# A change to a kernel

A Trainium2 kernel in raw Bass. Each change is traced through the code before it is run; then its result is given, and at the end why.

## The inputs

From the reference program:

~~~python
D_MODEL = 1024
BATCH = 1
SEQ = 512
DEPTH = 1
CHUNK = 64
Q_BLOCK = 128
HEAD_DIM = 64
H_FOX = 8
H_CHK = 8
W_FOX = H_FOX * HEAD_DIM
W_CHK = H_CHK * HEAD_DIM
LEFT_CHUNKS = 8
MAX_REL = 128
N_REL = 2 * MAX_REL + 1
N_BRANCH = 2
D_FF = 4 * D_MODEL
EPS = 1e-6
NEG = -1e30
N_IN = 3 * W_FOX + H_FOX + 3 * W_CHK + N_BRANCH * D_MODEL
SPLITS = tuple(np.cumsum([W_FOX, W_FOX, W_FOX, H_FOX, W_CHK, W_CHK, W_CHK]).tolist())
DEPTH_2 = 2
N_EVEN = (DEPTH_2 + 1) // 2
N_ODD = DEPTH_2 // 2
DN_ALPHA = (2.0 * DEPTH_2) ** 0.25
DN_BETA = (8.0 * DEPTH_2) ** -0.25
LN_EPS = 1e-5
RMS_EPS = 1e-6
GLA_HEADS = 4
GLA_DK = 64
GLA_DV = 128
GLA_GATE_RANK = 16
GLA_TAU = 16.0
GLA_QK = GLA_HEADS * GLA_DK
GLA_V = GLA_HEADS * GLA_DV
GLA_SPLITS = (GLA_QK, GLA_QK, GLA_V, GLA_V, GLA_GATE_RANK)
GLA_IN = sum(GLA_SPLITS)
GLA_OFFSETS = tuple(int(o) for o in np.cumsum(GLA_SPLITS)[:-1])
RW_HEADS = 8
RW_N = 64
RW_W = RW_HEADS * RW_N
RW_DECAY_RANK = 64
RW_A_RANK = 64
RW_GATE_RANK = 160
def setup_inputs(seed=0):
    out = dict(first_inputs(seed))
    for name, value in second_inputs(seed + 1).items():
        if name != "x":
            out[name + "_2"] = value
    return out
def setup_inputs(seed=0):
    import zlib
    import numpy as np
    out = dict(_drawn_inputs(seed))
    spreads = {}
    factors = {'norm1': 7.732,
     'norm2': 3.188,
     'gla_gate_b_2': 7.721,
     'gla_norm_g_2': 8.0,
     'rwkv_w2_2': 2.979,
     'rwkv_a0_2': 8.0,
     'rwkv_k_k_2': 8.0,
     'rwkv_k_a_2': 8.0,
     'rwkv_r_k_2': 3.261,
     'rwkv_ln_g_2': 8.0,
     'rwkv_ln_b_2': 8.0,
     'mla_q_norm_g_2': 8.0,
     'mla_w_q_b_2': 3.131,
     'mla_kv_norm_g_2': 8.0}
    for name, (base, spread) in spreads.items():
        noise = np.random.default_rng([zlib.crc32(name.encode()), seed]).standard_normal(out[name].shape)
        drawn = base * np.exp(spread * noise) if base else spread * noise
        out[name] = __import__('jax').numpy.asarray(drawn.astype(out[name].dtype))
    for name, factor in factors.items():
        out[name] = (out[name] * factor).astype(out[name].dtype)
    return out
~~~

## The kernel

This version passes the check below. Parts that the changes do not touch are left out, as marked.

~~~python
import math
from contextlib import ExitStack
import numpy as np
import concourse.bass as bass
from concourse import mybir
F32 = mybir.dt.float32
F32R = mybir.dt.float32r
BF16 = mybir.dt.bfloat16
I32 = mybir.dt.int32
ACT = mybir.ActivationFunctionType
ALU = mybir.AluOpType
AX = mybir.AxisListType
P = 128
T = 512
D = 1024
KD = D // P
NT = T // P
HD = 64
C32 = 32
NCH = T // C32
# ... lines 21 to 24 left out
DN_ALPHA = 4.0 ** 0.25
# ... lines 26 to 28 left out
    def __init__(self, sem):
        self.sem, self.base = sem, 0
    def at(self, n):
        return self.sem, n + self.base
class Chain:
    def __init__(self, eng, signal, before=0):
        self.eng, self.counter, self.before, self.n = eng, signal, before, 0
# ... lines 36 to 39 left out
class Core:
    def __init__(self, nc, ctx):
        self.nc, self.ctx, self.counters, self.stage_no = nc, ctx, {}, 0
    def sb(self, ctx, name, shape, dtype=F32, side="left"):
        return ctx.enter_context(self.nc.sbuf_tensor(f"{name}_{self.stage_no}", shape, dtype, side=side))
    def alias(self, name, shape, dtype, at):
        return self.nc.alloc_sbuf_tensor_at(f"{name}_{self.stage_no}", shape, dtype, offset=at)
    def ps(self, ctx, name, shape):
        return ctx.enter_context(self.nc.psum_tensor(f"{name}_{self.stage_no}", shape, F32))
    def sig(self, name):
        if name not in self.counters:
            self.counters[name] = Signal(self.ctx.enter_context(self.nc.semaphore(name)))
        return self.counters[name]
# ... lines 53 to 64 left out
def constants(core, A):
    nc, ctx = core.nc, core.ctx
    core.x = core.sb(ctx, "x", [P, KD, T])
    core.ident = core.sb(ctx, "ident", [P, P])
    core.ident16 = core.sb(ctx, "ident16", [P, P], BF16)
    core.ones = core.sb(ctx, "ones", [P, 32])
    core.mean_ones = core.sb(ctx, "mean_ones", [P, P])
    core.head_ones = core.sb(ctx, "head_ones", [P, P])
    core.centre = core.sb(ctx, "centre", [P, P])
    core.head_ident = core.sb(ctx, "head_ident", [P, HD])
    core.causal_mask = core.sb(ctx, "causal_mask", [P, P], BF16)
    core.chunk_mask = core.sb(ctx, "chunk_mask", [P, P], BF16)
    core.tri = core.sb(ctx, "tri", [P, 3, P])
    core.in_chunk = core.sb(ctx, "in_chunk", [P, CPT, HD])
    core.scan_keep = core.sb(ctx, "scan_keep", [P, T])
    core.pick_pair_head = core.sb(ctx, "pick_pair_head", [P, 4, P])
    core.of_own_half = core.sb(ctx, "of_own_half", [P, 2, HD])
# ... lines 82 to 88 left out
    for layer in range(2):
# ... lines 90 to 92 left out
    places, at = [], 0
    for name, src in vectors:
# ... lines 95 to 99 left out
    core.places, core.row_tiles = places, -(-at // P)
    core.vec = core.sb(ctx, "vec", [P, core.row_tiles * P])
    core.v = {name: core.vec[:, at:at + n] for name, _, at, n in places}
# ... lines 103 to 132 left out
    for n, (base, step) in enumerate([(-1, 1), (0, 1), (-1, -1)]):
# ... lines 134 to 137 left out
    for n, src in enumerate((core.tri[:, 0, :], core.tri[:, 2, :])):
        chain.link(e.tensor_tensor(core.of_own_half[:, n, :], src[:, 0:HD], src[:, HD:P], ALU.add))
def activations(core, ctx):
    core.AH = core.sb(ctx, "act_hi", [P, KD, T], F32R)
    core.AL = core.sb(ctx, "act_lo", [P, KD, T], F32R)
class Span:
    def __init__(self, signal, n):
        self.sem, self.before = signal.sem, signal.base
        signal.base += n
    def at(self, n):
        return self.sem, n + self.before
class Part:
    def __init__(self, g, kt, tiles, pieces, width):
        self.g, self.kt, self.tiles, self.pieces, self.width, self.n = g, kt, tiles, pieces, width, kt * tiles * width
        assert self.n <= KD * P
class Weights:
    LOADS = 3
    def __init__(self, core, ctx):
        self.parts, self.arrivals, self.issued = [], [0] * self.LOADS, 0
        self.raw = [core.sb(ctx, f"w32_{n}", [P, KD * P]) for n in range(self.LOADS)]
        self.landed = [core.sig(f"w_landed{n}") for n in range(self.LOADS)]
        self.hi, self.lo, self.used = core.sig("w_hi_ready"), core.sig("w_lo_ready"), core.sig("w_used")
    def add(self, kt, tiles, pieces, width=P):
# ... lines 161 to 169 left out
        for k0, kt, at, width, src in part.pieces:
# ... lines 171 to 182 left out
class Job:
    def __init__(self, weights, name, tiles, kt, pieces, group=1):
        self.name, self.tiles, self.kt, self.group = name, tiles, kt, group
        self.parts = [weights.add(kt, min(group, tiles - u), pieces(u)) for u in range(0, tiles, group)]
    def bind(self, operand, ready, epilogue):
        self.operand, self.ready, self.epilogue = operand, ready, epilogue
# ... lines 189 to 193 left out
        last = u % self.group == self.group - 1 or u == self.tiles - 1
        return self.part(u) if k == self.kt - 1 and last else None
    def factors(self, g, s, k):
        (w_hi, w_lo), at = g.split_of(self.part(s.u)), (s.u % self.group * self.kt + k) * P
        hi, lo = (x[:, s.cols] for x in self.operand(s, k))
        return (w_hi[:, at:at + P], hi), (w_hi[:, at:at + P], lo), (w_lo[:, at:at + P], hi)
class TokenJob(Job):
    def __init__(self, weights, name, kt, pieces, together=1):
        self.name, self.tiles, self.kt, self.group, self.together = name, NT, kt, NT, together
        self.parts = [weights.add(2, 1, pieces(k), T) for k in range(0, kt, 2)]
# ... lines 204 to 207 left out
    def factors(self, g, s, k):
        w_hi, w_lo = (w[:, k % 2 * T:k % 2 * T + T] for w in g.split_of(self.parts[k // 2]))
        hi, lo = (x[:, s.u * P:(s.u + 1) * P] for x in self.operand(s, k))
# ... lines 211 to 214 left out
WHOLE = slice(0, T)
HALVES = (slice(0, T // 2), slice(T // 2, T))
EDGE = 4
class Sub:
    def __init__(self, job, u, cols, group=1):
        self.job, self.u, self.cols, self.group = job, u, cols, group
        self.starts = [job.starts(u, k) if cols.start == 0 else None for k in range(job.kt)]
# ... lines 222 to 228 stand in the diff
        on_boundary(core, ctx, "w_gap", 512)
        self.w_hi = [core.sb(ctx, f"w_hi{r}", [P, KD * P], F32R) for r in range(self.SLOTS)]
        self.w_lo = [core.sb(ctx, f"w_lo{r}", [P, KD * P], F32R) for r in range(self.SLOTS)]
        self.first, self.end = jobs[0].parts[0].g, jobs[-1].parts[-1].g + 1
        self.subs = []
        tiles = [(j, u) for j in jobs for u in range(j.tiles)]
        starts = {j.name: next(n for n, tile in enumerate(tiles) if tile[0] is j) for j in jobs}
        starts["end"] = len(tiles)
        self.edges = {}
        n = 0
        while n < len(tiles):
            behind = next((name for name in norms if starts[name] == n + EDGE), None)
            ahead = next((name for name in norms if starts[name] == n), None)
            if behind or ahead:
                self.edges[behind or ahead, "tail" if behind else "head"] = len(self.subs)
                for h in range(2):
                    for i in range(EDGE):
                        group = 1 if behind else (EDGE, 2)[h] if i == 0 else 0 if i < (EDGE, 2)[h] else 1
                        self.subs.append(Sub(*tiles[n + i], HALVES[h], group))
# ... lines 248 to 254 stand in the diff
        self.bank = bank or [core.ps(ctx, f"acc{r}", [P, T]) for r in range(self.BANKS)]
# ... lines 256 to 262 stand in the diff
            found[s.job, s.u, s.cols.start, s.cols.stop] = s
            s.partner = found.get((s.job, s.u - 1, s.cols.start, s.cols.stop))
# ... lines 265 to 282 left out
    def start_of(self, job):
        return next(s.n for s in self.subs if s.job is job)
    def last_sub(self, job, u):
        return [s for s in self.subs if s.job is job and s.u == u][-1]
# ... lines 287 to 290 left out
    def dve_of(self, s):
        return self.dve.at(s.dves)
    def dve_through(self, e, n):
        if n >= 0 and self.subs[n].dves:
            e.wait_ge(*self.dve.at(self.subs[n].dves))
# ... lines 296 to 304 left out
    def replaced(self):
        parts = self.weights.parts
        return [(p, parts[p.g - self.SLOTS]) for p in parts[self.first + max(self.SLOTS, self.given):self.end]]
    def first_parts(self):
# ... lines 309 to 322 left out
    def multiply(self, e, group, between):
        w = self.weights
        kt = group[0].job.kt
# ... lines 326 to 342 left out
    def run(self, *hooks):
# ... lines 344 to 438 left out
    def __init__(self, dst, func=None, scale=1.0):
        self.dst, self.func, self.scale = dst, func or ACT.Copy, scale
# ... lines 441 to 457 left out
    def __init__(self, dst, share, shift, first=0):
        self.dst, self.share, self.shift, self.shifted = dst, share, shift, shift.shifted
        self.rest = shift.rest[:, first:first + share.shape[1]]
# ... lines 461 to 471 left out
    def __init__(self, core, ctx, shares, shifted):
        self.shares, self.shifted = shares, shifted
        self.rest = core.sb(ctx, "shift_rest", [P, sum(share.shape[1] for share in shares)])
        self.made = Span(core.sig("shift_made"), 1 + len(shares))
    def wait(self, e):
        e.wait_ge(*self.made.at(1 + len(self.shares)))
# ... lines 478 to 487 left out
    def __init__(self, core, alpha=1.0, x_ready=always):
        self.x, self.alpha, self.x_ready = core.x, alpha, x_ready
# ... lines 490 to 499 left out
    def __init__(self, r, y, high, low):
        self.r, self.y, self.high, self.low = r, y, high, low
# ... lines 502 to 521 left out
    def __init__(self, gate, y, high, low):
        self.gate, self.y, self.high, self.low = gate, y, high, low
# ... lines 524 to 548 left out
    def __init__(self, gates, y, high, low, gates_ready):
        self.gates, self.y, self.high, self.low, self.gates_ready = gates, y, high, low, gates_ready
# ... lines 551 to 573 left out
    def __init__(self, core, src, high, low, after=(-1,) * KD):
        self.src, self.high, self.low, self.after = src, high, low, after
        self.hi, self.lo = Span(core.sig("lead_hi"), len(after)), Span(core.sig("lead_lo"), len(after))
    def scalar_after(self, e, n):
        for k, after in enumerate(self.after):
# ... lines 579 to 581 left out
        for k, after in enumerate(self.after):
# ... lines 583 to 586 left out
    def wait(self, e, k):
        e.wait_ge(*self.lo.at(k + 1))
class Through(Hook):
    def __init__(self, core, tile, func, after):
        self.tile, self.func, self.after = tile, func, after
        self.done = Span(core.sig("through"), len(after))
    def scalar_after(self, e, n):
        for k, after in enumerate(self.after):
            if after == n:
                e.activation(self.tile(k), self.tile(k), self.func).then_inc(self.done.sem, 1)
    def wait(self, e):
        e.wait_ge(*self.done.at(len(self.after)))
class Square:
    def __init__(self, k, cols, h, after, before):
        self.k, self.cols, self.h, self.after, self.before = k, cols, h, after, before
class Norm(Hook):
    RING, LATE_SQUARES = T * 4, False
    def __init__(self, core, src, n, squares, high=None, low=None, in_place=True, g=None, b=None, eps=0.0, features=D,
                 spans=HALVES, level=(-1, -1), root=(0, 0), scale=(-1, -1), ready=None, readers=(), lane=0, free=None, free_bank=None):
        self.core, self.src, self.n, self.high, self.low, self.in_place = core, src, n, high, low, in_place
        self.g, self.b, self.eps, self.features, self.spans, self.ready = g, b, eps, features, spans, ready
        self.squares, self.level_after, self.root_before = squares, level, root
        self.scale_after = [[(after, 0, n)] if isinstance(after, int) else after for after in scale]
        self.readers, self.lane, self.free, self.free_bank = readers, lane, free, free_bank
# ... lines 611 to 619 left out
        split, odd = high is not None, n // 2
        self.hi, self.lo = Span(core.sig("norm_hi"), split * H * n), Span(core.sig("norm_lo"), split * H * (n - odd))
        self.lo_pool = Span(core.sig("norm_lo_pool"), split * H * odd)
        place = 0
# ... lines 624 to 641 left out
        bank, at = (self.core.stat_bank[h], T // 2) if self.H == 2 else (self.core.stat_bank[1], 0)
# ... lines 643 to 647 left out
    def out(self, h, k):
        if self.in_place:
            return self.src(k)[:, self.spans[h]]
        return self.core.norm_y[:, (h * self.n + k) % 4, 0:self.width]
# ... lines 652 to 682 left out
    def wait(self, e, s, k):
        for h, reader in enumerate(self.readers):
            if s.n == reader:
                e.wait_ge(*self.lo_at(h, k))
    def level(self, e, h):
        e.wait_ge(*self.summed.at(self.last_of[h] + 1))
        sums, level, at = self.sums_of(h), self.stat_of(h, 0), h * self.quarter
# ... lines 690 to 755 left out
    def __init__(self, core, mean=(0, 0), centre=(-1, -1), **kinds):
        n = KD
        super().__init__(core, lambda k: core.x[:, k, :], n, **kinds)
        self.mean_before, self.centre_after = mean, centre
        self.totals = [EDGE - 1 + EDGE - 1, EDGE - 1 + 2 * (EDGE - 1)]
        self.totalled, self.placed = Span(core.sig("norm_total"), self.totals[1]), Span(core.sig("norm_placed"), 2 * n)
        self.meant, self.centred = Span(core.sig("norm_mean"), 2), Span(core.sig("norm_centred"), 2 * n)
# ... lines 763 to 799 left out
    def wait_placed(self, e):
        e.wait_ge(*self.placed.at(2 * self.n))
# ... lines 802 to 823 left out
def norm_space(core, ctx, layer_norms=True, at=None, bank=None):
# ... lines 825 to 830 left out
    core.norm_squares = buffer("norm_squares", [P, Norm.RING])
    core.norm_stat = buffer("norm_stat", [P, 2, 3, P])
    if layer_norms:
        core.norm_total = buffer("norm_total", [P, T])
    else:
        core.norm_y = buffer("norm_y", [P, 4, T // 2])
    core.stat_bank = bank or [core.ps(ctx, f"norm_bank{n}", [P, T]) for n in range(2)]
def tile_of(x, at=0):
    return lambda k: x[:, at + k, :]
def operand_of(high, low, at=0):
    return lambda s, k: (high[:, at + k, :], low[:, at + k, :])
def behind(core, gemm, name, before, **kinds):
    tail = gemm.edges[name, "tail"]
    head = gemm.edges.get((name, "head"), len(gemm.subs))
# ... lines 845 to 849 left out
def rms_between(core, g, name, before, g_vec, in_place):
    tail, head, a, b, kinds = behind(core, g, name, before, g=g_vec, in_place=in_place, eps=1e-6)
# ... lines 852 to 856 left out
def ln_between(core, g, name, before, layer, half):
    tail, head, a, b, kinds = behind(core, g, name, before, g=core.v[f"ln_g{layer}{half}"],
# ... lines 859 to 864 left out
class Start(Hook):
# ... lines 866 to 885 left out
    def wait(self, e, s, k):
        if s.n == 0:
            e.wait_ge(*self.lo.at(k + 1))
# ... lines 889 to 891 left out
    def sync_first(self, e):
        core, weights = self.core, self.core.weights
# ... lines 894 to 987 left out
    def low(self, e, k):
        e.wait_ge(*self.hi.at(k + 1))
        e.scalar_tensor_tensor(out=self.core.AL[:, k, :], in0=self.bank[k][:, :], scalar=self.g[:, k:k + 1],
                               in1=self.core.AH[:, k, :].bitcast(F32), op0=ALU.mult, op1=ALU.subtract).then_inc(self.lo.sem, 1)
    def scalar_after(self, e, n):
        if n == -1:
# ... lines 994 to 1000 left out
            for k in range(KD):
                e.wait_ge(*self.normed.at(k + 1))
                e.activation(self.core.AH[:, k, :], self.bank[k][:, :], ACT.Identity, scale=self.g[:, k:k + 1])\
                 .then_inc(self.hi.sem, 1)
        if n == 2:
            e.wait_ge(*self.turned_rows.at(1))
            e.activation(self.core.vec[:, :], self.bank[7][:, 0:self.core.row_tiles * P], ACT.Copy).then_inc(self.kept_rows.sem, 1)
    def roots(self, e, t):
# ... lines 1009 to 1011 left out
        e.activation(self.junk[:, :], self.x_tok[:, t, :], ACT.Square, accum_out=self.sums[:, t:t + 1]).then_inc(self.squared.sem, 1)
        e.wait_ge(*self.squared.at(t + 1))
        e.activation(self.root[:, t:t + 1], self.sums[:, t:t + 1], ACT.Sqrt, scale=1.0 / D, bias=self.eps[:, 0:1])\
# ... lines 1015 to 1027 stand in the diff
        self.scored, self.maxed, self.exped, self.inverted, self.scaled, self.turned_p, self.ready_p = (
            Span(core.sig(f"a_{s}"), self.UNITS) for s in units)
# ... lines 1030 to 1036 left out
    def pair_ending(self, m, late):
        r, rest = divmod(m - late - 7, 8)
        return r if rest == 0 and 0 <= r < self.PAIRS else None
    def scores(self, e, n, units):
# ... lines 1041 to 1044 left out
        for m in range(n, n + units):
            head, i, keys = self.unit(m)
            e.matmul(self.score[m % 2][:, 0:keys], self.queries(head)[:, P * i:P * i + P], self.keys(head)[:, 0:keys],
                     start=True, stop=False)
        for m in range(n, n + units):
            head, i, keys = self.unit(m)
            self.bias(e, self.score[m % 2], head, keys).then_inc(self.scored.sem, 1)
# ... lines 1052 to 1060 left out
    def multiply(self, e, n):
        i, r = self.unit(n)[1], n // 8
        e.wait_ge(*self.ready_p.at(n + 1))
        if n % 8 == 1 and r >= 2:
            e.wait_ge(*self.kept.at(r - 1))
        elif n % 8 == 1 and self.before:
            e.wait_ge(*self.before.kept.at(self.before.PAIRS - 1 + r))
# ... lines 1068 to 1071 left out
        last.then_inc(self.multiplied.sem, 1)
# ... lines 1073 to 1083 left out
    def vector(self, e, a, b):
        for m in self.steps_in(a, b):
# ... lines 1086 to 1090 left out
                                negate=True).then_inc(self.maxed.sem, 1)
            if 0 <= m - self.SCALE < self.UNITS:
# ... lines 1093 to 1100 stand in the diff
        e.reciprocal(inverse, self.sums[:, n % 4:n % 4 + 1]).then_inc(self.inverted.sem, 1)
# ... lines 1102 to 1104 left out
    def scalar(self, e, a, b):
        for m in self.steps_in(a, b):
            n = m - self.TURN
            if 0 <= n < self.UNITS:
                width = (self.unit(n)[1] + 1) * P
                e.wait_ge(*self.turned_p.at(n + 1))
                if n >= 3:
                    e.wait_ge(*self.multiplied.at((n - 3) // 2 + 1))
                e.activation(self.probs_T[:, n % 3, 0:width], self.turned[n % 2][:, 0:width], ACT.Copy)\
                 .then_inc(self.ready_p.sem, 1)
            if m < self.UNITS:
                keys = self.unit(m)[2]
                e.wait_ge(*self.maxed.at(m + 1))
                if m >= 3:
                    e.wait_ge(*self.turned_p.at(m - 2))
# ... lines 1120 to 1125 stand in the diff
    else:
        probs, probs_T = (core.alias(name, [P, 3, T], F32, at + n * 3 * T * 4) for n, name in enumerate(("probs", "probs_T")))
# ... lines 1128 to 1133 stand in the diff
        self.H, self.core, self.fa, self.qs, self.ks, self.forget_bias = H, core, fa, qs, ks, forget_bias
        self.bias = core.sb(ctx, "forget_bias", [H, 1])
# ... lines 1136 to 1141 left out
    def place(self, g, n):
        self.g, self.n = g, n
    def wait(self, e):
        e.wait_ge(*self.row.at(16))
        e.wait_ge(*self.ones.at(1))
    def vector_after(self, e, n):
        z, steps = self.z[:, :], self.steps
        if n == self.n:
            e.wait_ge(*self.loaded.at(16))
            e.wait_ge(*self.g.act_of(self.g.subs[n]))
            e.memset(self.one[:, :], 1.0)
            e.tensor_scalar(z, self.fa[0:self.H, :], self.bias[:, 0:1], None, ALU.add).then_inc(steps.sem, 1)
            e.wait_ge(*steps.at(1))
            e.scalar_tensor_tensor(out=self.mag[:, :], in0=z, scalar=-1.0, in1=z, op0=ALU.mult, op1=ALU.max)\
             .then_inc(steps.sem, 1)
        if n == self.n + 2:
            e.wait_ge(*self.exps.at(2))
            e.scalar_tensor_tensor(out=self.log_f[:, :], in0=z, scalar=0.0, in1=self.soft[:, :], op0=ALU.min,
                                   op1=ALU.subtract).then_inc(steps.sem, 1)
            e.wait_ge(*steps.at(3))
            e.tensor_tensor_scan(self.cum[:, :], self.one[:, :], self.log_f[:, :], 0.0, ALU.mult, ALU.add)\
             .then_inc(steps.sem, 1)
            e.wait_ge(*steps.at(4))
            e.tensor_scalar(self.cum[:, :], self.cum[:, :], -1.0, None, ALU.mult).then_inc(steps.sem, 1)
# ... lines 1166 to 1179 left out
class Relative(Hook):
    def __init__(self, core, ctx, rel_bias, scratch, near, window):
        H = 8
        self.H, self.core, self.rel_bias, self.scratch, self.near, self.window = H, core, rel_bias, scratch, near, window
        self.ext, self.far = core.sb(ctx, "rel_extended", [H, EXTENDED]), core.sb(ctx, "rel_far", [P, H])
        self.loaded, self.extended = Span(core.sig("rel_loaded"), 16), Span(core.sig("rel_extended"), 1)
        self.stored, self.windows = Span(core.sig("rel_stored"), 16), Span(core.sig("rel_windows"), 32)
        self.made = Span(core.sig("rel_made"), 2)
    def wait(self, e):
        e.wait_ge(*self.made.at(2))
# ... lines 1190 to 1209 left out
class Rope(Hook):
# ... lines 1211 to 1231 left out
    def wait(self, e, n):
        e.wait_ge(*self.tiles[n][6][2].at(16 * len(self.tiles[n][4])))
# ... lines 1234 to 1240 left out
    def place(self, e, n):
        x, _, _, _, places, _, (_, turned, placed) = self.tiles[n]
        e.wait_ge(*turned.at(3))
        for rows, dst in places:
            e.dma_start(dst, x[rows, :]).then_inc(placed.sem, 16)
# ... lines 1246 to 1261 left out
    def gpsimd(self, e):
        self.place(e, 0)
        self.swap(e, 1)
        x, places, placed = self.again
# ... lines 1266 to 1272 left out
    def vector_after(self, e, n):
        step = n - self.first
# ... lines 1275 to 1322 left out
class RopeLoad(Hook):
    def __init__(self, rope, free):
        self.rope, self.free = rope, free
    def gpsimd(self, e):
        e.wait_ge(*self.free)
        self.rope.load(e)
class RopeFirst(Hook):
    def __init__(self, rope):
        self.rope = rope
    def gpsimd(self, e):
        self.rope.swap(e, 0)
class Results:
    def __init__(self, signal, names):
        self.counter, self.names = signal, list(names)
        self.index = {name: n + 1 for n, name in enumerate(self.names)}
        assert len(self.index) == len(self.names)
        self.marked = 0
# ... lines 1340 to 1343 left out
    def at(self, name, it=0, ahead=0):
        return self.counter.at(it * len(self.names) + (ahead * len(self.names) + self.index[name]))
# ... lines 1346 to 1348 left out
    def __init__(self, signal, names):
        super().__init__(signal, len(names))
        self.index, self.marked = {name: n + 1 for n, name in enumerate(names)}, 0
# ... lines 1352 to 1355 left out
    def of(self, name):
        return self.at(self.index[name])
# ... lines 1358 to 1394 left out
    def ready(self, free, norm, low_rank, keys, values, gates):
        self.free, self.norm, self.low_rank_there, self.keys_there = free, norm, low_rank, keys
        self.values_there, self.gates_there = values, gates
# ... lines 1398 to 1632 left out
    def __init__(self, core, ctx, A, at):
        self.core, self.end = core, at + 3 * T * 4
        self.warm, self.warmed = core.sb(ctx, "rw_warm", [P, 1]), Span(core.sig("rwp_warmed"), 1)
        self.wa, self.g2 = (core.alias(s, [P, T], F32, at + n * T * 4) for n, s in enumerate(("rw_wa", "rw_g2")))
        self.g2_tail = core.alias("rw_g2_tail", [32, T], F32, at + 2 * T * 4)
        self.sources = A["rwkv_w2_2"][0], A["rwkv_a2_2"][0], A["rwkv_g2_2"][0]
        self.loaded = Span(core.sig("rwp_loaded"), 64)
# ... lines 1640 to 2321 left out
    def low(self, e, t):
        cols = slice(t * P, (t + 1) * P)
        e.wait_ge(*self.act.of(f"hi{t}"))
        self.dve.mark(e.tensor_tensor(self.core.AL[:, 4:8, cols], self.o[:, 4:8, cols], self.core.AH[:, 4:8, cols].bitcast(F32),
                                      ALU.subtract), f"lo{t}")
# ... lines 2327 to 2394 left out
    def high(self, e, t):
        cols = slice(t * P, (t + 1) * P)
        e.wait_ge(*self.dve.of(f"out{t}"))
        self.act.mark(e.activation(self.core.AH[:, 4:8, cols], self.o[:, 4:8, cols], ACT.Copy), f"hi{t}")
# ... lines 2399 to 2438 left out
    def __init__(self, states, alpha):
        super().__init__(lambda u: states.early[:, u % 2, :], scale=1.0 / alpha)
        self.states = states
# ... lines 2442 to 2449 left out
def plan(core, A):
    w, jobs = core.weights, core.jobs
# ... lines 2452 to 2483 left out
    odd = A["mla_w_in_2"][0]
# ... lines 2485 to 2516 left out
def first_attentions(core, ctx, A, scratch, o, o_at, wide, wide_at):
# ... lines 2518 to 2556 left out
    def causal(e, s, head, keys):
# ... lines 2558 to 2569 left out
def mix_and_ffn(core, ctx, A, o, o_at, wide, wide_at):
# ... lines 2571 to 2574 left out
    hid_hi, hid_lo = (core.sb(ctx, f"hid_{s}", [P, KD, T], F32R) for s in ("hi", "lo"))
# ... lines 2576 to 2578 left out
    lead = Lead(core, tile_of(o), tile_of(hid_hi), tile_of(hid_lo), [k // 2 - 1 for k in range(KD)])
# ... lines 2580 to 2583 left out
    def hidden_ready(up):
        def ready(e, s, k):
            if s.n == g.start_of(s.job):
                e.wait_ge(*g.dve_of(g.last_sub(up, k)))
        return ready
    def mixed_ready(e, s, k):
        if s.u == 0:
            e.wait_ge(*g.dve_of(g.last_sub(J["branch"], 2 * k + 1)))
    J["last_gates"].bind(act, always, Keep(tile_of(wide, 12), ACT.Sigmoid))
    J["branch"].bind(lambda s, k: (hid_hi[:, 4 * (s.u % 2) + k, :], hid_lo[:, 4 * (s.u % 2) + k, :]), branch_ready,
                     GatedSum(wide, y, tile_of(core.AH), tile_of(core.AL), sigmoids.wait))
    J["mix"].bind(act, mixed_ready, Residual(core))
    for c in range(4):
        J[f"up{c}"].bind(act, lambda e, s, k: norm2.wait(e, s, k), ReluSquared(r, y, tile_of(hid_hi), tile_of(hid_lo)))
# ... lines 2598 to 2603 left out
    def normed(e, s, k):
        final.wait(e, s, k)
# ... lines 2606 to 2621 left out
    core.low_rank.last = len(g.subs) - 1
    core.low_rank.free = gla.dve.of(f"yb{NT - 1}")
# ... lines 2624 to 2638 stand in the diff
            self.names.append(up)
            J[up].bind(act, lambda e, s, k: self.first_norm.wait(e, s, k),
# ... lines 2641 to 2648 left out
            J[down].bind(operand_of(hid_hi, hid_lo), self.hidden_ready(J[up]), Residual(core, 1.0 if c else DN_ALPHA, always if c else self.x_ready))
# ... lines 2650 to 2658 stand in the diff
                e.wait_ge(*self.g.dve_of(self.g.last_sub(up, 2 * k + 1)))
        return ready
    def norms(self, g, behind_ffn):
        J, layer = self.core.jobs, self.layer
        self.g = g
# ... lines 2664 to 2670 stand in the diff
    norm_at = core.wide_at + KD * size
    bank = [core.ps(ctx, f"bank{n}", [P, T]) for n in range(8)]
    norm_space(core, ctx, at=norm_at, bank=bank[6:8])
    hid_at = nc.sbuf_base
# ... lines 2675 to 2681 stand in the diff
    early = core.alias("early", [P, 2, T], F32, tmp_at)
    states = States(core, o, wide[:, 0:4, :], decay, [wide[:, 8:12, :], G_second], [wide[:, 4:8, :], rate], gate, wide[:, 12, :],
# ... lines 2684 to 2687 left out
    values_at = core.wide_at
    v = core.alias("mla_v", [P, NT, 2 * T], F32, values_at)
    k_pe = core.alias("mla_k_pe", [P, T], F32, norm_at + 7 * size)
    qr, swapped = (core.alias(f"mla_{s}", [P, 2, T], F32, act_at + (n * KD + 6) * size) for n, s in
# ... lines 2692 to 2699 stand in the diff
        q_norm.wait(e, s, k)
    for name, epilogue in (("kv", Keep(tile_of(o, 6))), ("k_pe", Keep(lambda u: k_pe)), ("q", Keep(tile_of(o)))):
# ... lines 2702 to 2705 left out
    for quad in range(4):
        J[f"kn{quad}"].bind(operand_of(kv_hi, kv_lo), always, KeepHeads(lambda h, quad=quad: ks[:, quad % 2, h, :]))
        J[f"qr{quad}"].bind(act, q_normed, Keep(lambda u, quad=quad: qr[:, quad % 2, :]))
# ... lines 2709 to 2718 stand in the diff
                   level=(head + 6,), root=(head + 9,), scale=(head + 8,), readers=(v0,),
                   ready=lambda k, h: J["kv"].epilogue.there(g, g.sub_of(J["kv"], k, 1)))
    there = [g.last_sub(J["q"], k).n for k in range(6)]
    q_norm = Norm(core, tile_of(o), 6, [Square(k, WHOLE, 0, there[k], there[k] + 1.5) for k in range(6)],
                  tile_of(core.AH), tile_of(core.AL), g=core.v["q_g"], eps=1e-6, features=MLA_Q, spans=(WHOLE,),
# ... lines 2724 to 2729 stand in the diff
             [(slice(HD, HD + ROPE), ks[HD:HD + ROPE, 0, h, :]) for h in range(4)], scale)
    rope.add_again(k_pe[:, :], [(slice(HD, HD + ROPE), ks[HD:HD + ROPE, 1, h, :]) for h in range(4)])
# ... lines 2732 to 2735 left out
    def ready(e, n):
        if n % 16 == 0:
            e.wait_ge(*g.act_of(g.last_sub(J[f"qn{n // 16}"], 1)))
            if n == 0:
                rope.wait(e, 0)
            elif n == 16:
                rope.wait_again(e)
            rope.wait(e, n // 16 + 1)
    def causal(e, s, head, keys):
# ... lines 2745 to 2747 left out
    places = []
    for quad in range(1, 4):
# ... lines 2750 to 2760 stand in the diff
        left = behind + (i + 0.5) / n * total
# ... lines 2762 to 2767 left out
class TokenResidual(Epilogue):
    ACT_TAKES = (0, 0)
    def __init__(self, token_end, half):
        self.token_end, self.half = token_end, half
    def scalar(self, e, g, s):
        return
    def vector(self, e, g, s):
        x = self.token_end.rows(s.u, self.half)
        e.wait_ge(*g.finished(s))
# ... lines 2777 to 2787 stand in the diff
        self.turned, self.kept = Span(core.sig("end_turned"), 2 * NT), Span(core.sig("end_kept"), 2 * NT)
        self.counted, self.gathered = Span(core.sig("end_counted"), 2 * NT), Span(core.sig("end_gathered"), NT)
# ... lines 2790 to 2802 stand in the diff
        for n in range(2 * NT):
            if a <= self.turn_at + n < b:
                t, half = divmod(n, 2)
                if n == 0:
                    e.wait_ge(*self.g.dve_of(self.g.last_sub(self.before, KD - 1)))
                if n >= 2:
                    e.wait_ge(*self.kept.at(n - 1))
# ... lines 2810 to 2813 left out
    def scalar_after(self, e, m):
        n = m - self.turn_at
        if 0 <= n < 2 * NT:
            e.wait_ge(*self.turned.at(n + 1))
            e.activation(self.rows(*divmod(n, 2)), self.bank[n % 2][:, :], ACT.Copy).then_inc(self.kept.sem, 1)
# ... lines 2819 to 2829 left out
    def count(self, e, t, half):
        e.wait_ge(*self.g.dve_of(self.subs[t][half]))
# ... lines 2832 to 2852 left out
    def sync_last(self, e):
        for t in range(NT):
            for half in range(2):
# ... lines 2856 to 2871 stand in the diff
        wide, wide_at = core.sb(core.free_wide, "wide", [P, 2 * KD, T], side="right"), core.nc.sbuf_top
# ... lines 2873 to 2886 left out
        rwkv_chunks_stage(core, rw, decay, rate, gate, o, 4, [rw[:, 8:12, :], G_second], [rw[:, 4:8, :], rate], at)
# ... lines 2888 to 2898 stand in the diff
        scratch = nc.dram_tensor("rel_scratch", (8, EXTENDED), F32, kind="Internal").ap()
# ... lines 2900 to 2921 left out
~~~

## The check

Each version is built for the chip and then run in the instruction-level simulator with its race detector on. The run must end, and the outputs must be finite and agree with the reference within bounds. A version can fail by a data race, a semaphore race, a deadlock, NaN or inf, wrong values, a read of memory that it has not written, or a refusal by the build. The simulator fills memory that was never written with NaN and refuses most reads of bytes that still belong to an earlier tile.

## Change 1, to the kernel above

~~~diff
--- before.py
+++ after.py
@@ -222,7 +222,8 @@
         self.ends = [job.ends(u, k) if cols.stop == T else None for k in range(job.kt)]
 class Gemm:
     BANKS, FEW = 6, 2
-    def __init__(self, core, ctx, jobs, norms=(), first_parts=9, slots=5, few_banks=None, bank=None, given=0, few_first=None):
+    def __init__(self, core, ctx, jobs, norms=(), first_parts=9, slots=5, few_banks=None, bank=None, given=0, few_first=None,
+                 pair=None):
         self.core, self.ctx, self.weights, self.jobs, self.early = core, ctx, core.weights, jobs, first_parts
         self.given = given
         self.SLOTS = slots
@@ -248,7 +249,7 @@
                 n += EDGE
             else:
                 j, u = tiles[n]
-                together = j.together if isinstance(j, TokenJob) else 1
+                together = j.together if isinstance(j, TokenJob) else 2 if (j, u) == (pair, 0) else 1
                 for i in range(together):
                     self.subs.append(Sub(j, u + i, WHOLE, 0 if i else together))
                 n += together
@@ -256,7 +257,7 @@
         few, before = False, {}
         partial, made, made_act, acts, dves, found = 0, 0, 0, 0, 0, {}
         for n, s in enumerate(self.subs):
-            few = few or s.job is few_banks
+            few = (few or s.job is few_banks) and not (s.job is pair and s.u == 2)
             b = n % (self.FEW if few else States.ROOM if s.job is few_first else self.BANKS)
             s.n, s.acc, s.before = n, self.bank[b][:, s.cols], before.get(b)
             before[b] = s
@@ -1015,13 +1016,14 @@
          .then_inc(self.rooted.sem, 1)
 class PairAttention(Hook):
     SCALE, TURN, VALUES, OUT = 1, 2, 3, 4
-    def __init__(self, core, bank, places, queries, keys, values, out, bias, ready, before=None, apart=False):
+    def __init__(self, core, bank, places, queries, keys, values, out, bias, ready, before=None, apart=False,
+                 split=None):
         self.core, self.UNITS = core, len(places)
         self.PAIRS = self.UNITS // 8
         last, step = places[-1], places[-1] - places[-2]
         self.places = list(places) + [last + step * (n + 1) for n in range(self.OUT + 1)]
         self.queries, self.keys, self.values, self.out, self.bias, self.ready = queries, keys, values, out, bias, ready
-        self.before, self.apart = before, apart
+        self.before, self.apart, self.split = before, apart, split
         self.score, self.turned, self.o_bank = bank[0:2], bank[2:4], bank[4:6]
         self.probs, self.probs_T, self.neg_max, self.sums, self.inverse = core.pair_attention_space
         units = ("scored", "maxed", "exped", "inverted", "scaled", "turned_p", "ready_p")
@@ -1093,8 +1095,13 @@
                 self.scale(e, m - self.SCALE)
             r = self.pair_ending(m, self.OUT)
             if r is not None:
-                e.wait_ge(*self.multiplied.at(4 * (r + 1)))
-                e.tensor_copy(self.out(r), self.o_bank[r % 2][:, :]).then_inc(self.kept.sem, 1)
+                if self.split and r in self.split.DIRECT:
+                    self.split.low_of_bank(e, r, self.o_bank[r % 2])
+                else:
+                    e.wait_ge(*self.multiplied.at(4 * (r + 1)))
+                    e.tensor_copy(self.out(r), self.o_bank[r % 2][:, :]).then_inc(self.kept.sem, 1)
+            if self.split:
+                self.split.vector_step(e, m)
     def scale(self, e, n):
         keys, inverse = self.unit(n)[2], self.inverse[:, n % 4:n % 4 + 1]
         e.wait_ge(*self.exped.at(n + 1))
@@ -1120,6 +1127,12 @@
                 e.activation(self.probs[:, m % 3, 0:keys], self.score[m % 2][:, 0:keys], ACT.Exp,
                              bias=self.neg_max[:, m % 4:m % 4 + 1],
                              accum_out=self.sums[:, m % 4:m % 4 + 1]).then_inc(self.exped.sem, 1)
+            if self.split:
+                r = self.pair_ending(m, self.OUT)
+                if r in self.split.DIRECT:
+                    e.wait_ge(*self.multiplied.at(4 * (r + 1)))
+                    self.split.high_of_bank(e, r, self.o_bank[r % 2])
+                self.split.scalar_step(e, m)
 def pair_attention_space(core, ctx, at=None):
     if at is None:
         probs, probs_T = core.sb(ctx, "probs", [P, 3, T]), core.sb(ctx, "probs_T", [P, 3, T])
@@ -1128,6 +1141,31 @@
     core.pair_attention_space = (probs, probs_T,
                                  core.sb(ctx, "neg_max", [P, 4]), core.sb(ctx, "exp_sums", [P, 4]),
                                  core.sb(ctx, "inverse_sums", [P, 4]))
+class MixSplit:
+    DIRECT = (6, 7)
+    def __init__(self, core, src, high, low, steps, free):
+        self.src, self.high, self.low, self.steps, self.free = src, high, low, steps, free
+        self.hi, self.lo = Span(core.sig("split_hi"), KD), Span(core.sig("split_lo"), KD)
+    def scalar_step(self, e, m):
+        for k, step in enumerate(self.steps):
+            if m == step:
+                if k == 0:
+                    e.wait_ge(*self.free)
+                e.wait_ge(*self.attention.kept.at(k + 1))
+                e.activation(self.high(k), self.src(k), ACT.Copy).then_inc(self.hi.sem, 1)
+    def vector_step(self, e, m):
+        for k, step in enumerate(self.steps):
+            if m == step:
+                e.wait_ge(*self.hi.at(k + 1))
+                e.tensor_tensor(self.low(k), self.src(k), self.high(k).bitcast(F32), ALU.subtract).then_inc(self.lo.sem, 1)
+    def high_of_bank(self, e, r, bank):
+        e.activation(self.high(r), bank[:, :], ACT.Copy).then_inc(self.hi.sem, 1)
+    def low_of_bank(self, e, r, bank):
+        e.wait_ge(*self.hi.at(r + 1))
+        e.tensor_tensor(self.low(r), bank[:, :], self.high(r).bitcast(F32), ALU.subtract).then_inc(self.lo.sem, 1)
+    def ready(self, e, s, k):
+        if s.u == 0:
+            e.wait_ge(*self.lo.at(k + 1))
 class Forget(Hook):
     def __init__(self, core, ctx, fa, scratch_at, forget_bias, qs, ks):
         H = 8
@@ -2624,15 +2662,12 @@
     g.run(lead, sigmoids, norm2, final, shift, gla, core.low_rank)
     core.stage_no += 1
 class SwigluFfn:
-    def __init__(self, core, ctx, layer, o, hid_hi, hid_lo, mixed=None, token_end=None):
+    def __init__(self, core, layer, tmp, hid_hi, hid_lo, mixed, token_end=None):
         J = core.jobs
         self.core, self.layer = core, layer
-        r, y = (core.sb(ctx, f"tmp_{s}", [P, 2, T]) for s in "ry")
+        r, y = tmp
         act = operand_of(core.AH, core.AL)
-        if mixed is None:
-            self.lead = Lead(core, tile_of(o), tile_of(core.AH), tile_of(core.AL))
-            J[f"mix{layer}"].bind(act, self.mix_ready, Residual(core, DN_ALPHA))
-        self.names = mixed or [f"mix{layer}"]
+        self.names = mixed
         self.mix = J[self.names[-1]]
         for c in range(len(CHUNKS)):
             up, down = f"up{layer}{c}", f"down{layer}{c}"
@@ -2650,9 +2685,6 @@
     def x_ready(self, e, s, k):
         if s.u == 0:
             self.first_norm.wait_placed(e)
-    def mix_ready(self, e, s, k):
-        if s.u == 0:
-            self.lead.wait(e, k)
     def hidden_ready(self, up):
         def ready(e, s, k):
             if s.n == self.g.start_of(s.job):
@@ -2664,7 +2696,7 @@
         self.first_norm = ln_between(self.core, g, f"up{layer}0", self.mix, layer, 0)
         if behind_ffn:
             self.second_norm = ln_between(self.core, g, behind_ffn, J[self.names[-1]], layer, 1)
-def even_out_to_mla(core, ctx, A, o):
+def even_out_to_end(core, ctx, A, o, out):
     J, nc, size = core.jobs, core.nc, T * 4
     act_at = nc.sbuf_base
     activations(core, ctx)
@@ -2675,7 +2707,8 @@
     hid_hi, hid_lo = (core.sb(ctx, f"hid_{s}", [P, KD, T], F32R) for s in ("hi", "lo"))
     qs, ks = (core.alias(f"mla_{s}", [P, 2, 4, T], F32, hid_at + n * KD * size) for n, s in enumerate("qk"))
     tmp_at = nc.sbuf_base
-    ffn = SwigluFfn(core, ctx, 0, o, hid_hi, hid_lo, ["mix0a", "mix0b"])
+    tmp = [core.sb(ctx, f"tmp_{s}", [P, 2, T]) for s in "ry"]
+    ffn = SwigluFfn(core, 0, tmp, hid_hi, hid_lo, ["mix0a", "mix0b"])
     wide = core.wide
     assert core.recurrent_at == hid_at
     decay, rate, gate, G_second = core.recurrent
@@ -2692,8 +2725,13 @@
                    enumerate(("qr", "swapped")))
     pair_attention_space(core, ctx, norm_at)
     act = operand_of(core.AH, core.AL)
+    end = TokenEnd(core, ctx, A, out, values_at, norm_at + 4 * size)
+    odd = SwigluFfn(core, 1, tmp, hid_hi, hid_lo, ["mix1"], token_end=end)
     def normed(e, s, k):
         ffn.second_norm.wait(e, s, k)
+    def x_placed(e, s, k):
+        if s.u == 0:
+            ffn.second_norm.wait_placed(e)
     def kv_normed(e, s, k):
         kv_norm.wait(e, s, k)
     def q_normed(e, s, k):
@@ -2709,10 +2747,13 @@
         J[f"qn{quad}"].bind(act, always, KeepHeads(lambda h, quad=quad: qs[:, quad % 2, h, :], scale=scale))
     names = ffn.names + ["kv", "k_pe", "q"]
     names += [f"{s}{quad}" for quad in range(4) for s in (("v",) if quad < 2 else ()) + ("kn", "qr", "qn")]
-    g = Gemm(core, ctx, [J[name] for name in names], norms=("up00", "kv"), few_banks=J["v1"], bank=bank, given=8,
-             few_first=J["mix0a"])
+    split = MixSplit(core, tile_of(o), tile_of(core.AH), tile_of(core.AL), SPLIT_STEPS, core.weights.used.at(J["qn3"].parts[-1].g + 1))
+    J["mix1"].bind(act, split.ready, Residual(core, DN_ALPHA, x_placed))
+    g = Gemm(core, ctx, [J[name] for name in names + odd.names], norms=("up00", "kv", "up10"), few_banks=J["v1"], bank=bank, given=8,
+             few_first=J["mix0a"], pair=J["mix1"])
     states.g = g
     ffn.norms(g, "kv")
+    end.place(g, core.stat_bank, J["down11"], J["up12"], (J["last0"], J["last1"]), g.dve_of(g.last_sub(J["up10"], 11)))
     head, v0 = g.edges["kv", "head"], g.start_of(J["v0"])
     kv_norm = Norm(core, tile_of(o, 6), 2, [Square(k, WHOLE, 0, head + 4 + k, head + 7) for k in range(2)],
                    tile_of(kv_hi), tile_of(kv_lo), g=core.v["kv_g"], eps=1e-6, features=MLA_KV, spans=(WHOLE,),
@@ -2724,6 +2765,7 @@
                   level=(v0 - 1,), root=(v0 + 3,), scale=(v0 + 2,), readers=(g.start_of(J["qr0"]),), lane=1,
                   free=kv_norm.summed.at(2), free_bank=kv_norm.inverted.at(1),
                   ready=lambda k, h: J["q"].epilogue.there(g, g.sub_of(J["q"], k, 1)))
+    odd.norms(g, None)
     rope = Rope(core, ctx, A, values_at, g.start_of(J["up00"]) + 9)
     last_q = g.last_sub(J["q"], 5)
     rope.add(k_pe[:, :], swapped[:, 1, :], g.act_of(last_q), v0 + 3,
@@ -2750,11 +2792,15 @@
         first = g.start_of(J[f"kn{quad}"])
         span = [(first + n, t) for n, t in enumerate((1.4, 1.4, 4.1, 4.1, 4.1))]
         places += places_over(span, 16, 1.4)
-    places += [len(g.subs) + n / 16 for n in range(16)]
+    places += [g.start_of(J["mix1"]) + place for place in MIX_PLACES]
     mla = PairAttention(core, bank[2:8], places, of_quad(qs), of_quad(ks),
-                        lambda kt, head: v[:, kt, HD * head:HD * head + HD], tile_of(o), causal, ready)
-    g.run(states, RopeLoad(rope, states.dve.of("lo3")), ffn.first_norm, ffn.second_norm, kv_norm, RopeFirst(rope), q_norm, rope, mla)
+                        lambda kt, head: v[:, kt, HD * head:HD * head + HD], tile_of(o), causal, ready, split=split)
+    split.attention = mla
+    g.run(states, RopeLoad(rope, states.dve.of("lo3")), ffn.first_norm, ffn.second_norm, kv_norm, RopeFirst(rope), q_norm, rope, mla,
+          odd.first_norm, end)
     core.stage_no += 1
+SPLIT_STEPS = (48, 49, 50, 51, 52, 54)
+MIX_PLACES = [0.1 * n + 0.03 for n in range(16)]
 def places_over(span, n, behind):
     total, found = sum(t for _, t in span) - behind, []
     for i in range(n):
@@ -2777,11 +2823,11 @@
         e.wait_ge(*self.token_end.kept.at(2 * s.u + self.half + 1))
         e.tensor_tensor(x, x, s.acc, ALU.add).then_inc(g.dve.sem, 1)
 class TokenEnd(Hook):
-    def __init__(self, core, ctx, A, out):
+    def __init__(self, core, ctx, A, out, x_at, rows_at):
         self.core, self.out = core, out[0].rearrange("(t p) d -> t p d", p=P)
         self.sources = A["ln_g_2"][1, 1], A["ln_b_2"][1, 1]
-        self.x = core.sb(ctx, "x_tok", [P, NT, D])
-        self.g_rows, self.b_rows = core.sb(ctx, "end_g", [P, D]), core.sb(ctx, "end_b", [P, D])
+        self.x = core.alias("end_x", [P, NT, D], F32, x_at)
+        self.g_rows, self.b_rows = (core.alias(f"end_{s}", [P, D], F32, rows_at + n * D * 4) for n, s in enumerate("gb"))
         self.stats, self.moments = core.sb(ctx, "end_stats", [P, NT, 2, 6]), core.sb(ctx, "end_moments", [P, NT, 2])
         self.level, self.inverse, self.root = (core.sb(ctx, f"end_{s}", [P, NT]) for s in ("level", "inverse", "root"))
         self.loaded, self.stored = Span(core.sig("end_loaded"), 32), Span(core.sig("end_stored"), 16 * 2 * NT)
@@ -2790,13 +2836,14 @@
         self.levelled, self.inverted = Span(core.sig("end_levelled"), NT), Span(core.sig("end_inverted"), NT)
         self.rooted = Span(core.sig("end_rooted"), NT)
         self.centred, self.done = Span(core.sig("end_centred"), 2 * NT), Span(core.sig("end_done"), 2 * NT)
-    def place(self, g, bank, before, beside, last):
-        self.g, self.bank, self.before = g, bank, before
+    def place(self, g, bank, before, beside, last, rows_free):
+        self.g, self.bank, self.before, self.rows_free = g, bank, before, rows_free
         self.turn_at = g.start_of(beside) + 2
         self.subs = [[g.last_sub(job, t) for job in last] for t in range(NT)]
     def rows(self, t, half):
         return self.x[:, t, half * T:(half + 1) * T]
     def gpsimd(self, e):
+        e.wait_ge(*self.rows_free)
         for dst, src in zip((self.g_rows, self.b_rows), self.sources):
             e.dma_start(dst[:, :], src.partition_broadcast(P)).then_inc(self.loaded.sem, 16)
     def tensor(self, e, a, b):
@@ -2856,16 +2903,6 @@
                 e.wait_ge(*self.done.at(2 * t + half + 1))
                 e.dma_start(self.out[t][:, half * T:(half + 1) * T], self.rows(t, half)).then_inc(self.stored.sem, 16)
         e.wait_ge(*self.stored.at(16 * 2 * NT))
-def odd_out(core, ctx, A, o, out):
-    norm_space(core, ctx)
-    hid_hi, hid_lo = (core.sb(ctx, f"hid_{s}", [P, KD, T], F32R) for s in ("hi", "lo"))
-    J, end = core.jobs, TokenEnd(core, ctx, A, out)
-    ffn = SwigluFfn(core, ctx, 1, o, hid_hi, hid_lo, token_end=end)
-    g = Gemm(core, ctx, [J[name] for name in ffn.names], norms=("up10",), first_parts=1)
-    ffn.norms(g, None)
-    end.place(g, core.stat_bank, J["down11"], J["up12"], (J["last0"], J["last1"]))
-    g.run(ffn.lead, ffn.first_norm, end)
-    core.stage_no += 1
 def first_block(core, A, scratch, o, o_at):
     with ExitStack() as c:
         activations(core, c)
@@ -2888,11 +2925,8 @@
 def second_block(core, A, o, out):
     recurrence(core, o)
     with ExitStack() as p:
-        even_out_to_mla(core, p, A, o)
+        even_out_to_end(core, p, A, o, out)
     core.free_wide.close()
-    with ExitStack() as p:
-        activations(core, p)
-        odd_out(core, p, A, o, out)
 def transformer_program(nc, A, out):
     with ExitStack() as ctx:
         core = Core(nc, ctx)
~~~

### Trace

**Step 1. Hunks in order.**
- `Gemm.__init__` gains `pair`. Tile 0 of the pair job is issued with tile 1 as a group of 2, and `few` ends at tile 2 of that job, which widens its banks from 2 to 6.
- `PairAttention` gains `split`. Pair endings 6 and 7 go from the PSUM bank straight to AH/AL, with new DVE and ACT steps.
- New `MixSplit`, with semaphores `split_hi` and `split_lo` (8 each).
- `SwigluFfn` loses its own temporaries, `lead` and `mix_ready`. `tmp` is passed in.
- `even_out_to_mla` becomes `even_out_to_end`. It adds `TokenEnd`, the layer 1 FFN, a third norm edge `up10`, and `MIX_PLACES`/`SPLIT_STEPS`.
- `TokenEnd` uses aliases `end_x` at `values_at` and `end_g`/`end_b` at `norm_at + 4 * size`, with a new Pool wait `rows_free`.
- `odd_out` and its stage are removed.

**Step 2. Sub list around mix1.** Mix1 has 8 tiles. At u=0, `(j, u) == (pair, 0)` gives `together` 2, with group values 2 and 0. Tiles 2 and 3 are single. At u=4, `starts["up10"] == n + EDGE` holds, so the tail edge is recorded and halves are made. The pair does not step over the edge, since 0, 2, 3, 4 are visited. With `pair=None`, no job equals None, so other stages are unchanged.

**Step 3. Banks.** While `few` holds, the banks are `n % 2`, so u=0 and u=1 get 0 and 1 in some order. From u=2 the expression is False and stays False, because no later job is v1. Tile 2 onwards can use banks 0 to 5, and attention holds 2,3 (score), 4,5 (turned) and 6,7 (o_bank). Does the bank's `before` sub cover attention's readers? It does not, but PE has waited for them elsewhere. `multiply` waits `ready_p.at(n + 1)`, so the last `turned` copy is complete, and that unit's exp precedes its scale and transpose. Both readers of the score bank, the DVE max and the ACT exp, lie before that. PE issues u=2 after the last `multiply`, so banks 2 to 5 are safe.

**Step 4. Banks 6 and 7.** ACT reads with `high_of_bank` after `multiplied.at(4 * (r + 1))`, which is 28 for r=6 and 32 for r=7. DVE reads only after `hi.at(r + 1)`. The two engines therefore never share the bank at once. The subtract has one PSUM input, which is legal. The norm sums of mix1 write bank 6 in the tail and bank 7 in the head of up10, after PE has waited `lo.at(8)` at k=7. That closes both reads.

**Step 5. Counts of `kept`.** It now gets 6 increments, r=0 to 5. Does a wait ask for 7 or 8? In `multiply`, r=7 asks `kept.at(6)` and r=6 asks 5. `MixSplit` asks at most `kept.at(6)` for k=5. No later attention uses the span. All are met.

**Step 6. Step numbers.** Three quads give 48 places and `MIX_PLACES` gives 16, so UNITS is 64 and PAIRS is 8. Pair endings fall at m = 11 + 8r: r=5 at 51, r=6 at 59, r=7 at 67. The splits for k=0 to 5 run at 48, 49, 50, 51, 52 and 54. For k=5, `kept.at(6)` was issued by DVE at 51. The `hi` order is therefore 48..54, 59, 67 and `lo` has the same order, so each count names the right tile.

**Step 7. Can PE block on `lo` while attention still needs PE?** The places are 0.03 + 0.1(m-48), and the five extra steps extend them to 2.03. The last values matmul, n=63 at m=66, is at 1.83. Ending r=7 at m=67 is at 1.93, and m=68 does nothing in the printed parts. In a pair with kt=8, each k occupies 0.25. The k=0 matmul needs `lo.at(1)`, from m=48 at 0.03, whose max needs PE's scores. The k=6 matmul needs the values matmul at m=58, place 1.03. The k=7 matmul, slot 1.75 to 2.0, needs the one at 1.83. If `between` issues a slot's steps before that slot's matmuls, every need is already issued. If it issues them afterwards, k=0 already locks. The deciding lines (326 to 342) are left out.

**Step 8. The same question for ACT and DVE.** Step 67 at 1.93 lies inside the pair's second sub, while the epilogue of u=0 needs its own k=7 matmuls, which wait for `lo.at(8)`. `run` must issue both subs' steps before the first epilogue. Its body is left out. Groups with sizes 2 and 0 already exist through `together` and through the head edges, so grouping is not new to it, but that alone does not prove the order.

**Step 9. First attention step of quad 3.** PE at 0.03 waits for the ACT epilogue of qn3's last tile and `rope.wait(e, 4)`. The epilogue belongs to the previous sub. The rope step placements are left out (2732 to 2735), so whether the last rope vector step precedes mix1 is not visible. This remains a risk of deadlock.

**Step 10. AH and AL reuse.** The first split waits `weights.used.at(qn3 last g + 1)`, so PE has finished reading AH/AL for qn3. Tiles 6 and 7 are also `qr` and `swapped`. They are written only after `multiplied` 28, and PE reached that after `rope.wait`, which counts the placing DMAs. For the low part, `o` is ordered by `kept`, then `hi`. Each AL tile is written before `lo.at(k + 1)`, which PE awaits at u=0, and u=1 follows in PE order.

**Step 11. Norm space.** `probs` and `probs_T` cover norm_at to +6 sizes, and the squares ring takes +0 to +4. The new norm writes after DVE's epilogue of mix1's tile 1. By then ACT has waited `multiplied` 32, and DVE `hi` 8. Stat and total occupy +4 to +6.5, and `end_g`/`end_b` take +4 to +8, the end of `wide`. Their DMA waits for `up10` tile 11's DVE epilogue, while the ring at +0 to +4 is left alone. That the norm's last stat read precedes this is plausible: normed operands are needed at the head of up10. Its exact placement is left out.

**Step 12. `end_x`.** It takes NT*D*4 = 16384 bytes, exactly the bytes of `mla_v`. Its first write is ACT's copy in up12, after `turned`, which PE issues long after the last values matmul. `qs`/`ks` alias `hid_hi`/`hid_lo`, which up10 overwrites after the attention reads, ordered through `lo`.

**Step 13. Removed parts.** `lead` and `mix_ready` go together, and `split.ready` stands in their place. The x update of mix1 waits `second_norm.wait_placed` through `x_placed`. `odd.norms` is called after `q_norm`, so the spans on the shared norm semaphores stay in execution order. `end` is last among the hooks, so its Pool wait blocks no earlier Pool work. Space shrinks or stays equal.

**Step 14. Weighing.** No printed line gives a wrong value, a race or an unwritten read. The riskiest new access is the tiles from u=3 on writing former attention banks, closed by `e.wait_ge(*self.ready_p.at(n + 1))`. What remains is a deadlock if the unseen issue order or the rope steps disagree with the places. The places fit under 2.0 for every step that matters, which favours a run that ends. The forecast is a pass, with deadlock the runner-up.

Verdict before the run: it passes the check (chance of passing: 68 in 100).

### Result

The version passed the check. It also gave the right result on a Trainium2 chip.

## Why change 1 passed

A near version deadlocked:

~~~text
DeadlockException: Deadlock detected!
simulate(): machine quiescent with 55 timeline(s) still parked — deadlock:
  core 0 I-11918: parked on SemWait { wait: SyncWait { sync_type: semaphore, id: 104, ant_name: Some("w_lo_ready"), wait_mode: sem_ge_imm, wait_value: Some(234), wait_reg: None }, receive_overhead_ns: 0 }
  core 0 I-12340: parked on SemWait { wait: SyncWait { sync_type: semaphore, id: 167, ant_name: Some("norm_hi"), wait_mode: sem_ge_imm, wait_value: Some(82), wait_reg: None }, receive_overhead_ns: 35 }
[cut]
~~~

From that version to this one:

~~~diff
--- before.py
+++ after.py
@@ -2754,5 +2754,4 @@
     states.g = g
     ffn.norms(g, "kv")
-    odd.norms(g, None)
     end.place(g, core.stat_bank, J["down11"], J["up12"], (J["last0"], J["last1"]), g.dve_of(g.last_sub(J["up10"], 11)))
     head, v0 = g.edges["kv", "head"], g.start_of(J["v0"])
@@ -2767,4 +2766,5 @@
                   free=kv_norm.summed.at(2), free_bank=kv_norm.inverted.at(1),
                   ready=lambda k, h: J["q"].epilogue.there(g, g.sub_of(J["q"], k, 1)))
+    odd.norms(g, None)
     rope = Rope(core, ctx, A, values_at, g.start_of(J["up00"]) + 9)
     last_q = g.last_sub(J["q"], 5)
~~~

`Span.__init__` takes its offset when it is built: `self.before = signal.base`, then `signal.base += n`. All norms share `norm_hi` and the other norm semaphores, so they must be constructed in the order in which they run. Layer 1's first norm runs after attention, hence after `kv_norm` and `q_norm`. Here `odd.norms(g, None)` stands after `q_norm` is built, which keeps each offset equal to the increments already made.

The near version called it right after `ffn.norms(g, "kv")`. Its `norm_hi` span is 2 halves times 8 tiles, 16 counts, so `kv_norm` and `q_norm` began 16 too high. They waited for increments that only the later norm makes, and that norm sits behind them. The message fits: one parked wait is `norm_hi` at 82. If the five full norms built before `kv_norm` there each take 16 (the two of the earlier stage are not fully printed), 82 is 80 plus `kv_norm`'s 2, where this order asks 66. That pairing is likely, since the message does not name the owner. The `w_lo_ready` wait at 234 is likely a consequence: weight work stalls once matmuls stop. The rule comes from the code, and the message agrees with it.

The trace in hindsight. The forecast was right. Step 13 decided it: `odd.norms` "is called after `q_norm`", so shared spans follow execution order. It gave this one sentence and did not rank it in step 14, which named bank reuse as riskiest.

One statement is false. Step 13: "Space shrinks or stays equal." The merged stage gains at least `end_stats` 192, `end_moments` 32 and three small tiles 48, 272 bytes per partition; it fits.

Steps 7, 8 and 9 rested on left-out issue order and rope placement, and step 11 called the last stat read "plausible". The pass settles the deadlock doubts of steps 7 to 9 and, in the simulator, step 11's order. The chip run gave the right result too.

To carry over. When stages are merged and several objects reserve ranges of one shared counting semaphore at construction, list the construction order beside the execution order; a later-running object built early makes the earlier ones wait for its increments.
